# Residual block with two gated feed-forwards around a three-branch token mixer

A Trainium2 kernel in Tile, and a series of changes to it. Each change is traced through the code, then its result is given.

The kernel keeps 528 tokens in transposed layout, 1024 features as `KD = 8` blocks of 128 partitions, and runs a feed-forward, a mixer with Fourier, convolution and recurrent branches, and a second feed-forward. Most products split each operand into a high and a low float32r part and add three matmuls in PSUM. `unit` loads weights through the `ws`, `wh` and `wl` slots and accumulates over the blocks into `pb` or `pd` banks, which ScalarE or VectorE evict. Small work such as norm statistics runs as generators that `tick` and `drain` interleave with the matmuls. The framework inserts the semaphores from recorded tile accesses, and a tile takes its slot at its first write once an earlier tile has released it.

## The inputs

The reference program's inputs, by name, type and shape:

~~~text
x: float32 [1, 512, 1024]
meta_tokens: float32 [16, 1024]
norm_gains: float32 [1, 6, 1024]
ffn1_wi: float32 [1, 1024, 5632]
ffn1_wo: float32 [1, 2816, 1024]
ffn2_wi: float32 [1, 1024, 5632]
ffn2_wo: float32 [1, 2816, 1024]
w_in: float32 [1, 1024, 7184]
sconv_w: float32 [1, 3, 512]
dn_conv_w: float32 [1, 3, 1536]
dn_A_log: float32 [1, 2, 4]
dn_dt_bias: float32 [1, 2, 4]
dn_norm: float32 [1, 128]
w_fourier: float32 [1, 512, 1024]
w_sconv_out: float32 [1, 512, 1024]
w_dn_out: float32 [1, 512, 1024]
w_out: float32 [1, 1024, 1024]
~~~

## The kernel

This version passes the check below. Parts that the changes do not touch are left out, as marked.

~~~python
import math
from contextlib import ExitStack
import numpy as np
import concourse.bass as bass
import concourse.tile as tile
from concourse import bass_utils, mybir
F32 = mybir.dt.float32
F32R = mybir.dt.float32r
I32 = mybir.dt.int32
AF = mybir.ActivationFunctionType
ALU = mybir.AluOpType
PSUM = bass.MemoryType.PSUM
DRAM = bass.MemoryType.DRAM
P = 128
NM = 16
S = 512
L = S + NM
D = 1024
FF = 2816
KD = D // P
KF = FF // P
HN = L // 2
NH = 4
EPS = 1e-6
OUT = (P, KD * S)
WARM = 9
AHEAD = 150
AHEAD2 = 200
XF = 6.0
XAHEAD = 150
URGENT = 450
CHUNKS = (range(0, 4), range(4, 8), range(8, 12), range(12, 16), range(16, 19), range(19, 22))
NU = max(len(c) for c in CHUNKS)
FIRST = 4
XW = 5.0
KW = 9.0
QW = 12.0
AB = 3.0
KB = 5
SB0 = 4
SB1 = 5
FIN = 10.0
FV = 4.0
KN = 13.0
SC = 1.8
ZW = 14.0
F1 = 4.0
AB2 = 18.0
C0 = 8.0
C1 = 8.0
S0 = 1.4
S1 = 1.3
FW = 8.0
NFOLD = L // 2 + 1
NTAB = 266
_C = {}
_o = 0
for _n, _w in (("triF", 128), ("triB", 128), ("bones", 128),
               ("sel0", 128), ("sel1", 128), ("i64", 64), ("mF", 64), ("mB", 64), ("mrow", 1),
               ("epsc", 1), ("c64", 128), ("s64", 128)):
    _C[_n] = (_o, _w)
    _o += _w
NCONST = _o
def constants():
    c = np.zeros((P, NCONST), np.float32)
    def put(n, a):
        o, w = _C[n]
        c[:, o:o + w] = a
    i = np.arange(P)
    same = (i[:, None] // 64) == (i[None, :] // 64)
    put("triF", same & (i[:, None] <= i[None, :]))
    put("triB", same & (i[:, None] >= i[None, :]))
    put("bones", same)
    put("sel0", (i[:, None] < 64) & np.ones((1, P), bool))
    put("sel1", (i[:, None] >= 64) & np.ones((1, P), bool))
    q = np.arange(64)
    put("i64", (i[:, None] % 64) == q[None, :])
    put("mF", np.where((i[:, None] % 64) <= q[None, :], 0.0, -1e30))
    put("mB", np.where((i[:, None] % 64) >= q[None, :], 0.0, -1e30))
    put("mrow", (i < NM)[:, None])
    put("epsc", np.full((P, 1), EPS))
    ang = 2 * np.pi * (np.outer(q, q) % 64) / 64
    sc = 1.0 / math.sqrt(L * 64)
    for n, f in (("c64", np.cos(ang)), ("s64", np.sin(ang))):
        b = np.zeros((P, P))
        b[:64, :64] = f * sc
        b[64:, 64:] = f * sc
        put(n, b)
    n = np.arange(3 * P)
    k = np.arange(NTAB)
    a2 = 2 * np.pi * (np.outer(n, k) % L) / L
    live = (n < NFOLD)[:, None]
    tab = np.stack([np.cos(a2) * live, np.sin(a2) * live]).reshape(2, 3, P, NTAB)
    return c, np.ascontiguousarray(tab.transpose(2, 0, 1, 3), dtype=np.float32)
class Cols:
    def __init__(self, a, m, b, joined):
        self.u = slice(a, b)
        self.halves = (slice(a, m), slice(m, b))
        self.joined = joined
ALLC = Cols(0, HN, L, False)
NEAR = Cols(NM - 4, HN + 6, L, False)
REAL = Cols(NM, NM + S // 2, L, True)
class Out:
    def __init__(self, full, half):
        self.full, self.half = full, half
class Tensor:
    def __init__(self, nc):
        self.e, self.at = nc.tensor, 0.0
    def matmul(self, out, lhsT, rhs, **kw):
        n = 1
        for d in rhs.shape[1:]:
            n *= d
        m = 1
        for d in lhsT.shape[1:]:
            m *= d
        if rhs.dtype == F32R:
            self.at += max(0.107, n / 2400 + 0.0025)
        else:
            self.at += 4 * max(0.0535 * m / P, n / 2400)
        return self.e.matmul(out, lhsT, rhs, **kw)
    def transpose(self, *a):
        self.at += 0.109
        return self.e.transpose(*a)
class K:
    def __init__(self, tc, A, ctx):
        self.tc, self.nc, self.A = tc, tc.nc, A
        self.n = 0
        self.sides = []
        self.T = Tensor(tc.nc)
        e = ctx.enter_context
        self.cp = e(tc.tile_pool(name="cp", bufs=1))
        self.cp2 = e(tc.tile_pool(name="cp2", bufs=1, space=DRAM))
        self.xp = e(tc.tile_pool(name="xp", bufs=1))
        self.wp = e(tc.tile_pool(name="wp", bufs=5))
        self.tp = e(tc.tile_pool(name="tp", bufs=1))
        self.pb = e(tc.tile_pool(name="pb", bufs=4, space=PSUM))
        self.pd = e(tc.tile_pool(name="pd", bufs=4, space=PSUM))
    def uid(self, s):
        self.n += 1
        return f"{s}_{self.n}"
    def t(self, pool, tag, shape, dt=F32, bufs=None):
        kw = {} if bufs is None else {"bufs": bufs}
        return pool.tile(shape, dt, tag=tag, name=self.uid(tag), **kw)
    def big(self):
        return self.t(self.pb, "pb", [P, 512])
    def dnp(self):
        return self.t(self.pd, "pd", [P, 512])
    def c(self, n):
        o, w = _C[n]
        return self.const[:, o:o + w]
    def xtile(self, dt=F32R):
        return self.t(self.xp, "x", [P, KD, L], dt, 2)
    def htile(self):
        return self.t(self.xp, "h", [P, KD, L])
    def ytile(self, shape=None, dt=F32):
        return self.t(self.xp, "y", shape or [P, KD, HN], dt, 2)
    def small(self):
        return self.t(self.tp, "s", [P, HN], F32, 2)
    def side(self, gen, wait):
        self.sides.append([self.T.at + wait, gen])
    def tick(self):
        for s in list(self.sides):
            if s[0] <= self.T.at:
                w = next(s[1], None)
                if w is None:
                    self.sides.remove(s)
                else:
                    s[0] = self.T.at + w
    def drain_to(self, name):
        while any(g.__name__ == name for _, g in self.sides):
            self.T.at = max(self.T.at, min(s[0] for s in self.sides))
            self.tick()
    def drain(self):
        while self.sides:
            self.T.at = max(self.T.at, min(s[0] for s in self.sides))
            self.tick()
    def load(self, src, nk=KD, to=None):
        nc = self.nc
        src = src if isinstance(src, list) else [src]
        n = nk * len(src)
        with self.tc.high_priority(AHEAD):
            st = self.t(self.wp, "ws", [P, KD, P], F32, 2)
            h, l = to or (self.t(self.wp, "wh", [P, KD, P], F32R), self.t(self.wp, "wl", [P, KD, P], F32R))
            for i, a in enumerate(src):
                nc.sync.dma_start(st[:, i * nk:(i + 1) * nk], a)
            nc.scalar.copy(h[:, :n], st[:, :n])
            nc.vector.tensor_tensor(l[:, :n], st[:, :n], h[:, :n].bitcast(F32), op=ALU.subtract)
        return h, l
    def split(self, h, l, src):
        self.nc.scalar.copy(h, src)
        self.nc.vector.tensor_tensor(l, src, h.bitcast(F32), op=ALU.subtract)
    def mm(self, views, w, x, wk, xk, start, stop, onto=False):
        (h, l), (xh, xl) = w, x
        for i, (a, b) in enumerate(((h, xh), (h, xl), (l, xh))):
            for p, c in views:
                self.T.matmul(p, a[:, wk], b[:, xk, c], start=start and i == 0 and not onto, stop=stop and i == 2,
                              skip_group_check=onto)
    def outs(self, C, new=None):
# ... lines 199 to 204 left out
        return Out(v, v)
    def unit(self, src, x, C, nk=KD, new=None):
        w, o = self.load(src, nk), self.outs(C, new)
        for k in range(nk):
            if k:
                self.tick()
            self.mm(o.full, w, x, k, k, k == 0, k == nk - 1)
        return o
    def stat(self, parts):
        nc, T = self.nc, self.T
        w = parts[0][0].shape[1]
        n = -(-w // P)
        q = w // n
        m = n * len(parts)
        b = self.dnp()
        for i, (acc, _) in enumerate(parts):
            for j in range(n):
                T.matmul(b[:q, i * n + j:i * n + j + 1], acc[:, j * q:(j + 1) * q], self.ones[:, :1], start=True, stop=True)
        rt = self.t(self.tp, "rt", [P, 8])
        with self.tc.high_priority(URGENT):
            self.root(b[:q, :m], rt[:q, :m])
        yield 1.5
        for i, (_, dst) in enumerate(parts):
            b = self.dnp()
            for j in range(n):
                T.matmul(b[:, j * q:(j + 1) * q], rt[:q, i * n + j:i * n + j + 1].to_broadcast([q, P]), self.ident[:q, :q],
                         start=True, stop=True)
            with self.tc.high_priority(URGENT):
                nc.scalar.copy(dst, b[:, :w])
    def root(self, ps, dst):
        self.nc.scalar.activation(dst, ps, AF.Sqrt, bias=self.eps[:ps.shape[0]])
        self.nc.vector.reciprocal(dst, dst)
    def xstat(self, C, hT, rx, wait=XW, first=0):
        V, ACT = self.nc.vector, self.nc.scalar
        W = C.halves[0].stop - C.halves[0].start
# ... lines 240 to 249 left out
        def gen():
            yield from self.stat(parts)
            yield 0.0
        self.side(gen(), wait)
    def start_y(self, C):
        W = C.halves[0].stop - C.halves[0].start
        y = [self.ytile() for _ in range(2)]
        acc = [self.t(self.tp, "acc", [P, HN], F32, 2)[:, :W] for _ in range(2)]
        return y, acc
    def evict_y(self, *a, **kw):
        with self.tc.high_priority(URGENT):
            self.leave_y(*a, **kw)
    def leave_y(self, ya, m, ps, gain=None, table=KD - 2):
        y, acc = ya
        ACT, V = self.nc.scalar, self.nc.vector
# ... lines 265 to 276 left out
        if m == table:
            ACT.activation(self.junk, acc[0][:, :1], AF.Sqrt)
    def part(self, tile, x, c, w, first=None, ahead=None):
        m, flat = tile
        p = self.big()[:, :w]
        if first is not None:
            with self.tc.high_priority(AHEAD):
                self.nc.scalar.copy(p, first[:, m, :w])
        for i, (wt, a, b) in enumerate(flat):
            if ahead:
                ahead()
            self.mm([(p, c)], wt, x, a, b, i == 0, i == len(flat) - 1, first is not None)
        return p
    def start(self, xT, gpre, srcs):
        nc, T, C = self.nc, self.T, ALLC
        V, ACT = nc.vector, nc.scalar
# ... lines 293 to 319 left out
        for _ in range(WARM):
            T.matmul(warm[:, :P], self.ones, self.ones, start=True, stop=True)
        os = [self.outs(C), self.outs(C), self.outs(C, self.dnp)]
        order = [(j, k) for k in range(KB) for j in range(3)] + [(j, k) for j in range(3) for k in range(KB, KD)]
        for j, k in order:
            self.mm(os[j].full, ws[j][1:], x, k, k, k == 0, k == KD - 1)
        self.xstat(C, hT, rx)
        return hT, (x, os)
    def edge(self, C, hT, ya, gpost, gpre, tail, switch, nxt, keep=None):
        nc = self.nc
        V, ACT = nc.vector, nc.scalar
        W = C.halves[0].stop - C.halves[0].start
        r = self.t(self.tp, "r", [P, L])
        x = (self.xtile(), self.xtile())
        self.rx = rx = self.t(self.tp, "rx", [P, L])
        def step(i, k):
            c = C.halves[i]
            t = self.small()[:, :W]
            V.scalar_tensor_tensor(t, ya[0][i][:, k, :W], self.gains[:, gpost, k:k + 1], r[:, c],
                                   op0=ALU.mult, op1=ALU.mult)
            V.tensor_tensor(hT[:, k, c], hT[:, k, c], t, op=ALU.add)
            if keep is not None:
                nc.gpsimd.dma_start(keep[:, k, i * W:(i + 1) * W], hT[:, k, c])
            g = self.gains[:, gpre, k:k + 1]
            ACT.activation(x[0][:, k, c], hT[:, k, c], AF.Copy, scale=g)
            V.scalar_tensor_tensor(x[1][:, k, c], hT[:, k, c], g, x[0][:, k, c].bitcast(F32),
                                   op0=ALU.mult, op1=ALU.subtract)
        tiles, tx, tc, more = tail()
        if more:
            ws = [self.load(a) for a in nxt]
        for t in tiles:
            self.evict_y(ya, t[0], [(0, self.part(t, tx, tc[0], W, more and ya[0][0]))], table=KD - 2)
        post = [self.stat([(ya[1][i], r[:, C.halves[i]])]) for i in range(2)]
        def early():
            for _ in range(7 if more else 5):
                yield
            next(post[0])
            for _ in range(4):
                yield
            next(post[0], None)
            for k in range(3):
                step(0, k)
        e = early()
        for t in tiles:
            self.evict_y(ya, t[0], [(1, self.part(t, tx, tc[1], W, more and ya[0][1], lambda: next(e, None)))], table=-1)
        for k in range(3, KD):
            step(0, k)
        switch()
        if not more:
            ws = [self.load(a) for a in nxt]
        n = len(nxt)
        os = [self.outs(C, self.dnp if i == 2 else None) for i in range(n)]
        LAG = 2
        for i in range(KD + LAG):
            if i in (SB0, SB1):
                next(post[1], None)
            for j in range(n):
                k = i - (LAG if j >= 2 else 0)
                if 0 <= k < KD:
                    self.mm(os[j].half[:1], ws[j], x, k, k, k == 0, k == KD - 1)
        for k in range(KD):
            step(1, k)
            for j in range(n):
                self.mm(os[j].half[1:], ws[j], x, k, k, k == 0, k == KD - 1)
        self.xstat(C, hT, rx, *((XF, 60) if keep is not None else ()))
        return x, os
    def finish(self, hT, ya, tail, out):
        nc, T = self.nc, self.T
        V, ACT = nc.vector, nc.scalar
        W = S // 2
        cA, cB = REAL.halves
        y, acc = ya
        tiles, tx, tc, _ = tail()
        last = tiles[-1][0]
        outA = out[:, :KD * W].rearrange("p (k c) -> p k c", k=KD)
        outB = out[:, KD * W:].rearrange("p (t f) -> p t f", t=2)
        r = self.t(self.tp, "r", [P, L])
        rt = self.t(self.tp, "rt", [P, 8])
        two = lambda a: a.rearrange("p k l -> p (k l)")[:, :2 * D].rearrange("p (t f) -> p t f", t=2)
        hB, oB = two(self.xtile(F32)), two(self.xtile(F32))
        ident = self.ident
        yT = []
        for t in tiles:
            self.evict_y(ya, t[0], [(0, self.part(t, tx, tc[0], W, y[0]))], 5, -1)
        bs = []
        def early():
            for _ in range(7):
                yield
            st = self.stat([(acc[0], r[:, cA])])
            next(st)
            for _ in range(4):
                yield
            next(st, None)
            for k in range(KD):
                t = self.small()
                V.tensor_tensor(t[:, :W], y[0][:, k, :W], r[:, cA], op=ALU.mult)
                V.tensor_tensor(hT[:, k, cA], hT[:, k, cA], t[:, :W], op=ALU.add)
                (nc.sync if k % 2 else nc.scalar).dma_start(outA[:, k], hT[:, k, cA])
            for _ in range(2):
                yield
            for t in range(2):
                for f in range(2):
                    b = self.dnp()
                    for i in range(4):
                        T.transpose(b[:, i * P:(i + 1) * P],
                                    hT[:, 4 * f + i, cB.start + t * P:cB.start + (t + 1) * P], ident)
                        if i % 2:
                            yield
                    ACT.copy(hB[:, t, f * 512:(f + 1) * 512], b)
            bs.extend(self.big() for _ in range(2))
            yT.extend([self.dnp() for _ in range(2)] for _ in range(2))
            for m in range(last):
                for t in range(2):
                    T.transpose(yT[t][m // 4][:, (m % 4) * P:(m % 4 + 1) * P], y[1][:, m, t * P:(t + 1) * P], ident)
                if m % 2:
                    yield
            for t in range(2):
                T.matmul(bs[t][:, :1], acc[1][:, t * P:(t + 1) * P], self.ones[:, :1], start=True, stop=False)
# ... lines 438 to 456 left out
    def scaled(self, dst, o, off=0):
        for p, c in o.full:
            self.nc.vector.tensor_tensor(dst[:, c.start + off:c.stop + off], p, self.rx[:, c], op=ALU.mult)
    def raw(self, dst, o, off=0):
        for p, c in o.full:
            self.nc.scalar.copy(dst[:, c.start + off:c.stop + off], p)
    def open_ffn(self):
        ctx = ExitStack()
        self.gp = ctx.enter_context(self.tc.tile_pool(name=self.uid("gp"), bufs=1))
        return ctx
    def ev(self):
        return self.t(self.gp, "ev", [P, 2, L], F32, 2)
    def seven(self, hT, C, gpre):
        V, ACT = self.nc.vector, self.nc.scalar
        W = C.halves[0].stop - C.halves[0].start
# ... lines 472 to 477 left out
        X = {}
        def put(n, h, l, src):
            self.split(h, l, src)
            X[n] = (h, l)
# ... lines 482 to 497 left out
    def pair_load(self, w1, w2):
        nc = self.nc
        V = nc.vector
        out = {}
        with self.tc.high_priority(AHEAD2):
# ... lines 503 to 507 left out
            nc.sync.dma_start(fc[:, hi], w2[:, hi])
            def put(f, a, b, w=KD, tag="w", pool=self.wp, bufs=None):
                h = self.t(pool, tag + "h", [P, w, P], F32R, bufs)
                l = self.t(pool, tag + "l", [P, w, P], F32R, bufs)
                self.split(h, l, f[:, :w])
                for n, q in ((a, lo), (b, hi)):
                    if n:
                        out[n] = (h[:, q], l[:, q])
# ... lines 516 to 524 left out
    def ffn(self, pre, wi, wo, C, hT, gpre, again, gain=None):
        nc = self.nc
        V, ACT, T = nc.vector, nc.scalar, self.T
        x, os = pre
        u = C.u
        W = C.halves[0].stop - C.halves[0].start
        G = {}
# ... lines 532 to 539 left out
        def silu(a):
            ACT.activation(a[:, u], a[:, u], AF.Silu)
# ... lines 542 to 576 left out
        def second(ci, m, w, new=None):
            n = len(CHUNKS[ci])
            o = self.outs(C, new)
            def ks(r):
                for k in r:
                    self.mm(o.full, w, G[ci], (m % 2) * n + k, k, k == 0, k == n - 1)
            def evict():
                ps = [(i, p) for i, (p, _) in enumerate(o.half)]
                with urgent():
                    for i, p in ps:
                        y = ya[0][i][:, m, :W]
                        if ci:
                            V.tensor_tensor(y, y, p, op=ALU.add)
                        else:
                            ACT.copy(y, p)
            return ks, evict, n
        def double(ci, m, to=None):
            c = CHUNKS[ci]
            return self.load([wo[i][:, c.start:c.stop] for i in (m, m + 1)], len(c), to)
        ws = [double(0, m) for m in range(0, FIRST, 2)]
        with self.tc.high_priority(XAHEAD):
            rest()
        us = [second(0, m, ws[m // 2], self.dnp if m < 2 else None) for m in range(FIRST)]
        for ks, _, n in us:
            ks(range(n - 1))
        for ks, evict, n in us:
            ks([n - 1])
            evict()
        hx = self.t(self.xp, "h", [P, KD, L], F32R).rearrange("p k c -> p (k c)")
        room = [hx[:, i * D:(i + 1) * D].rearrange("p (k c) -> p k c", k=KD) for i in range(4)]
        line = [(0, m) for m in range(FIRST, KD)] + [(c, m) for c in range(1, len(CHUNKS) - 1) for m in range(KD)]
        ready = {}
        at = limit = 0
        acc = 0.0
        def fetch(i):
            if i < len(line) and i not in ready:
                ready[i] = double(*line[i], (room[i // 2 % 2], room[2 + i // 2 % 2]) if i else None)
        def whole():
            nonlocal at
            fetch(at // 2 * 2)
            ks, evict, n = second(*line[at], ready[at // 2 * 2])
            ks(range(n))
            evict()
            at += 1
            fetch(at // 2 * 2 + (at % 2) * 2)
        def slot(rate):
            nonlocal acc
            acc += rate
            while acc >= 0.999 and at < limit:
                acc -= 1.0
                whole()
        bank0, *bank1, bank2 = (self.dnp()[:, :W] for _ in range(4))
        def product(n, st, bank, start):
            (wh, wl), (xh, xl) = st.w[n], X[n]
            for k in range(4):
                for i, (p, q) in enumerate(((wh, xh), (wh, xl), (wl, xh))):
                    T.matmul(bank, p[:, k], q[:, k], start=start and k == 0 and i == 0, stop=k == 3 and i == 2,
                             skip_group_check=True)
        class Pair:
            pass
        def one(m):
            st = Pair()
            st.m, st.w = m, self.pair_load(wi[m], wi[KF + m])
            if m == CHUNKS[1].start:
                for b in (*bank1, bank2):
                    T.matmul(b, st.w[1][0][:, 0], X[1][0][:, 0], start=True, stop=True)
            st.b1 = bank1[m % 2]
            product(1, st, bank0, True)
# ... lines 645 to 647 left out
        def five(st):
            b4 = self.big()[:, :W]
            product(5, st, b4, True)
            st.p5 = self.t(self.gp, "p5", [P, HN], F32, 2)[:, :W]
            with urgent():
                ACT.copy(st.p5, b4)
        def two(st):
            product(2, st, bank0, False)
            st.ev = self.ev()
            with urgent():
                ACT.activation(st.ev[:, 0, :W], bank0, AF.Silu)
        def six(st):
            product(6, st, st.b1, False)
            with urgent():
                ACT.copy(bank2, st.b1)
# ... lines 663 to 669 left out
        def four(st):
            product(4, st, bank2, False)
            with urgent():
                ACT.activation(st.ev[:, 0, W:2 * W], bank2, AF.Silu, scale=-1.0)
                pair(st.m, st.ev[:, 0, :2 * W], st.ev[:, 1, :2 * W])
# ... lines 675 to 710 left out
        def tail():
            n = len(CHUNKS[fin])
            q = KD * P * 3 // 4
            h, l = (self.t(self.gp, i, [P, 3, 4, HN], F32R).rearrange("p a k c -> p (a k c)") for i in ("h3", "l3"))
            at = lambda a, i: a[:, i * q:(i + 1) * q].rearrange("p (k c) -> p k c", c=P)
            ws = [double(fin, m, (at(h, m // 2), at(l, m // 2))) for m in range(0, KD, 2)]
            return [(m, [(ws[m // 2], (m % 2) * n + k, k) for k in range(n)]) for m in range(KD)], G[fin], C.halves, True
        return hT, ya, tail
    def open_mixer(self):
        ctx = ExitStack()
        tc, nc, A = self.tc, self.nc, self.A
        mp = self.mp = ctx.enter_context(tc.tile_pool(name="mp", bufs=1))
        self.dr = ctx.enter_context(tc.tile_pool(name="dr", bufs=1, space=DRAM))
        self.dctx = ctx.enter_context(ExitStack())
        self.dp = self.dctx.enter_context(tc.tile_pool(name="dp", bufs=1))
        self.t3 = lambda: self.t(mp, "t3", [P, 530], F32, 6)
        self.t2 = lambda: self.t(mp, "t2", [P, 512], F32, 4)
        self.const = self.t(mp, "const", [P, NCONST])
        nc.sync.dma_start(self.const, A["const"])
        self.convw = self.t(mp, "convw", [P, 16, 3])
        nc.sync.dma_start(self.convw, A["convw"])
        self.dnpar = self.t(mp, "dnpar", [P, 17])
        nc.sync.dma_start(self.dnpar, A["dnpar"])
        return ctx
    def mixer(self, pre, hT):
        nc, A = self.nc, self.A
        x, os = pre
        self.x = x
        self.keep = self.t(self.dr, "keep", [P, KD, S])
        nc.sync.dma_start(self.keep, hT[:, :, NM:])
        self.tab = self.t(self.mp, "tabz", [P, 2, 3, NTAB])
        nc.sync.dma_start(self.tab, A["tab"])
        partial = self.htile()[:, :, :S]
        self.beta = None
        self.ssq = self.t(self.mp, "ssq", [P, 4, 4])
        st = self.dn_new(0)
        raws = [self.t3() for _ in range(3)]
        for b, o in zip(raws, os):
            self.raw(b, o, 1)
        o = self.unit(A["wab"], x, ALLC)
        o2 = self.unit(A["win"][17], x, NEAR)
        o3 = self.unit(A["win"][24], x, ALLC, new=self.dnp)
        self.drain()
        self.ab_in(o)
        q1 = self.t3()
        self.scaled(q1, o2, 1)
        for b in raws:
            v = b[:, 1:L + 1]
            nc.vector.tensor_tensor(v, v, self.rx, op=ALU.mult)
        ks = [self.qkv(st, 1, j, self.act(0, 1, j, raws[j])) for j in range(2)]
        v0 = self.t3()
        self.scaled(v0, o3, 1)
        self.rx2 = self.t(self.tp, "r", [P, L])
        nc.vector.tensor_tensor(self.rx2, self.rx, self.rx, op=ALU.mult)
        def front():
            kn = self.knorm(st, ks)
            yield next(kn)
            next(kn, None)
            self.qkv(st, 0, 0, self.act(0, 0, 0, raws[2]))
            yield F1
            self.qkv(st, 0, 1, self.act(0, 0, 1, q1))
            yield F1
            self.qkv(st, 2, 0, self.act(0, 2, 0, v0))
        self.side(front(), KW)
        sh, sl = self.ytile([P, 4, S], F32R), self.ytile([P, 4, S], F32R)
        self.sconv(0, sh, sl)
        self.qkv_unit(st, 2, 1)
        self.side(self.dn_core(st, S0), C0)
        for q in range(1, 4):
            self.sconv(q, sh, sl)
        self.branch(1, A["wsc"], (sh, sl), partial, True)
        kk = [self.pre(1, 1, j) for j in range(2)]
        qq = [self.pre(1, 0, j) for j in range(2)]
        self.drain()
        st = self.dn_new(1)
        self.side(self.knorm(st, [self.qkv(st, 1, j, kk[j]) for j in range(2)]), 0.0)
        for j in range(2):
            self.qkv(st, 0, j, qq[j])
        for j in range(2):
            self.qkv_unit(st, 2, j)
        self.side(self.dn_core(st, S1), C1)
        fh, fl = self.ytile([P, 4, S], F32R), self.ytile([P, 4, S], F32R)
        for q in range(4):
            o = self.unit(A["win"][q], x, ALLC)
            self.fold(q, o, fh, fl)
            self.tick()
        self.drain_to("fold")
        sz = self.t(self.mp, "tabz", [P, 4, S])
        for q in range(4):
            o = self.unit(A["win"][28 + q], x, REAL)
            nc.vector.tensor_tensor(sz[:, q], o.full[0][0], self.rx[:, NM:], op=ALU.mult)
            nc.scalar.activation(sz[:, q], sz[:, q], AF.Silu)
            self.tick()
        self.side(self.dn_finish(0, sz), 2.0)
        self.branch(0, A["wf"], (fh, fl), partial)
        dh, dl = self.ytile([P, 4, S], F32R), self.ytile([P, 4, S], F32R)
        def last():
# ... lines 808 to 812 left out
        def ready():
# ... lines 814 to 817 left out
            mm = self.dctx.enter_context(self.tc.tile_pool(name="mm", bufs=1))
# ... lines 819 to 823 left out
        CS = Cols(0, S // 2, S, True)
        NT = 3
# ... lines 826 to 831 left out
        def tail():
            ws = [(m, self.load(A["wout"][m])) for m in range(KD - NT, KD)]
            return [(m, [(w, k, k) for k in range(KD)]) for m, w in ws], (mh, ml), CS.halves, None
        return hT, ya, tail
    def branch(self, n, w, v, partial, first=False, last=None, ready=None):
# ... lines 837 to 844 left out
        def value(m, g, out):
# ... lines 846 to 850 left out
            if first:
                nc.vector.tensor_tensor(partial[:, m], g, ps, op=ALU.mult)
            else:
                nc.vector.tensor_tensor(g, g, ps, op=ALU.mult)
                nc.vector.tensor_tensor(partial[:, m], partial[:, m], g, op=ALU.add)
            if out is not None:
                self.split(out[0][:, m], out[1][:, m], partial[:, m])
            self.tick()
        if last:
            last()
        N = 4 if ready else 2
        gs = [gate(m) for m in range(N)]
        out = ready() if ready else None
        for m in range(KD):
            if m and m + N - 1 < KD:
                gs.append(gate(m + N - 1))
            value(m, gs[m], out)
        return out
    def fold(self, q, o, fh, fl):
        nc = self.nc
        H = L // 2
        rows = (P, P, NFOLD - 2 * P)
        u = self.t3()
        self.scaled(u, o)
        eo = self.t3()
        ue, uo = eo[:, :NFOLD], eo[:, NFOLD:2 * NFOLD]
        rev = u[:, L - 1:H:-1]
        nc.vector.tensor_tensor(ue[:, 1:H], u[:, 1:H], rev, op=ALU.add)
        nc.vector.tensor_tensor(uo[:, 1:H], u[:, 1:H], rev, op=ALU.subtract)
        nc.vector.tensor_copy(ue[:, 0:H + 1:H], u[:, 0:H + 1:H])
        nc.vector.memset(uo[:, 0:H + 1:H], 0.0)
        def fold():
            z = self.t(self.mp, "zfold", [P, 2, 3, P])
            for i, (src, tb) in enumerate(((ue, "c64"), (uo, "s64"))):
                pz = self.dnp()
                for a in range(3):
                    self.T.matmul(pz[:rows[a], a * P:(a + 1) * P], src[:, a * P:a * P + rows[a]],
                                     self.c(tb), start=True, stop=True)
                nc.scalar.copy(z[:, i, 0:2], pz[:, :2 * P].rearrange("p (a b) -> p a b", a=2))
                nc.scalar.copy(z[:rows[2], i, 2], pz[:rows[2], 2 * P:3 * P])
            yield FV
            pe, po = self.dnp(), self.dnp()
            for i, pp in ((1, po), (0, pe)):
                for a in range(3):
                    self.T.matmul(pp[:, :NTAB], z[:rows[a], i, a], self.tab[:rows[a], i, a],
                                     start=a == 0, stop=a == 2)
            so = self.t2()
            nc.scalar.copy(so[:, :NTAB], po[:, :NTAB])
            y = self.t2()
            nc.vector.tensor_tensor(y[:, 0:H + 1 - NM], pe[:, NM:H + 1], so[:, NM:H + 1], op=ALU.subtract)
            nc.vector.tensor_tensor(y[:, S - 1:H - NM:-1], pe[:, 1:H], so[:, 1:H], op=ALU.add)
            self.split(fh[:, q], fl[:, q], y)
        self.side(fold(), FW)
    def conv(self, dst, src, wi, n):
        nc = self.nc
        w = self.convw[:, wi]
        nc.scalar.activation(dst, src[:, 1:1 + n], AF.Copy, scale=w[:, 1:2])
        nc.vector.scalar_tensor_tensor(dst, src[:, 0:n], w[:, 0:1], dst, op0=ALU.mult, op1=ALU.add)
        nc.vector.scalar_tensor_tensor(dst, src[:, 2:2 + n], w[:, 2:3], dst, op0=ALU.mult, op1=ALU.add)
    def sconv(self, q, sh, sl):
        nc, A = self.nc, self.A
        ch = self.t3()
        nc.vector.memset(ch[:, L + 1:], 0.0)
        for p, c in self.unit(A["win"][8 + q], self.x, NEAR).full:
            nc.vector.tensor_tensor(ch[:, c.start + 1:c.stop + 1], p, self.rx2[:, c], op=ALU.mult)
        self.tick()
        for p, c in self.unit(A["win"][12 + q], self.x, NEAR).full:
            w = ch[:, c.start + 1:c.stop + 1]
            nc.vector.tensor_tensor(w, w, p, op=ALU.mult)
        self.tick()
        t = self.t2()
        self.conv(t, ch[:, NM:], q, S)
        nc.vector.tensor_tensor(t, t, self.rx[:, NM:], op=ALU.mult)
        o = self.unit(A["win"][4 + q], self.x, REAL)
        nc.vector.tensor_tensor(t, t, o.full[0][0], op=ALU.mult)
        self.split(sh[:, q], sl[:, q], t)
        self.tick()
    def ab_in(self, o):
        ab = self.t3()
        for p, c in o.full:
            self.nc.vector.tensor_tensor(ab[:16, c], p[:16], self.rx[:16, c], op=ALU.mult)
        self.side(self.ab(ab), AB)
    def ab(self, ab):
        nc = self.nc
        pt = self.dnp()
        for t in range(4):
            self.T.transpose(pt[:, t * 16:(t + 1) * 16], ab[:16, NM + t * P:NM + (t + 1) * P],
                                self.ident[:16, :16])
        self.T.transpose(pt[:16, 64:80], ab[:16, 0:16], self.ident[:16, :16])
        mp = self.mp
        W = [P, 4, 2, 5]
        be = self.t(mp, "be", [P, 88])
        beta, e = (be[:, i:i + 40].rearrange("p (h d t) -> p h d t", h=4, d=2) for i in (0, 40))
        ea = be[:, 80:]
        la = self.t(mp, "la", W)
        nc.gpsimd.memset(beta, 0.0)
        nc.gpsimd.memset(la, 0.0)
        for dst, o in ((beta, 0), (la, 8)):
            for r, ts in ((P, slice(0, 4)), (16, slice(4, 5))):
                for d in range(2):
                    src = pt[:r, 0:80].rearrange("p (t k) -> p k t", t=5)[:, o + 4 * d:o + 4 * d + 4, ts]
                    nc.vector.tensor_copy(dst[:r, :, d, ts], src)
        f = lambda a: a.rearrange("p h d t -> p (h d t)")
        b8 = lambda o: self.dnpar[:, o:o + 8].rearrange("p (h d) -> p h d", h=4)[:, :, :, None].to_broadcast(W)
        new = lambda n: self.t(mp, n, W)
        V, ACT = nc.vector, nc.scalar
        V.tensor_tensor(la, la, b8(8), op=ALU.add)
# ... lines 958 to 967 left out
        NT = 8
# ... lines 969 to 994 left out
    def dn_new(self, r):
        dp = self.dp
        return (r, self.t(dp, "kq", [P, 2, 8, P]), self.t(dp, "kn", [P, 2, 4, P]), self.t(dp, "vn", [P, 2, 4, P]),
                self.t(dp, "km", [32, 2, P]), self.t(dp, "vm", [32, 2, P]), self.t(dp, "kmT", [P, 2, 32]))
    def qkv_unit(self, st, kind, j):
        u = self.qkv(st, kind, j, self.pre(st[0], kind, j))
        self.tick()
        return u
    def pre(self, r, kind, j):
        o = self.unit(self.A["win"][16 + 4 * kind + 2 * r + j], self.x, NEAR if kind == 0 else ALLC)
        b = self.t3()
        self.scaled(b, o, 1)
        return self.act(r, kind, j, b)
    def act(self, r, kind, j, b):
        self.nc.vector.memset(b[:, 0:L + 2:L + 1], 0.0)
        u = self.t3()
        a = NM if kind == 0 else 0
        self.conv(u[:, a:L], b[:, a:], 4 + 4 * kind + 2 * r + j, L - a)
        self.nc.scalar.activation(u[:, a:L], u[:, a:L], AF.Silu)
        return u
    def qkv(self, st, kind, j, u):
        nc = self.nc
        V, ACT, T = nc.vector, nc.scalar, self.T
        r, kq, kn, vn, km, vm, kmT = st
        h = 2 * r + j
        ident = self.ident
        if kind == 1:
            um = self.t(self.mp, "um", [P, 32], F32, 4)
            V.memset(um[:, NM:], 0.0)
            V.tensor_copy(um[:, :NM], u[:, :NM])
            return u, um
        if kind == 0:
            for hf in range(2):
                ACT.copy(kq[:, j, hf::2, (1 - hf) * 64:(1 - hf) * 64 + 64],
                         u[:, NM:L].rearrange("p (t a i) -> p t a i", a=2, i=64)[:, :, hf])
            def gen():
                b = self.dnp()
                for t in range(4):
                    T.transpose(b[:, t * P:(t + 1) * P], u[:, NM + t * P:NM + (t + 1) * P], ident)
                self.sumsq(b, self.ssq[:, h])
                yield 0.0
            self.side(gen(), QW)
            return
        um = self.t(self.mp, "um", [P, 32], F32, 4)
        V.memset(um[:, NM:], 0.0)
        V.tensor_copy(um[:, :NM], u[:, :NM])
        def gen():
            bank, bm = self.dnp(), self.dnp()
            for i in range(4):
                T.transpose(bank[:, i * P:(i + 1) * P], u[:, NM + i * P:NM + (i + 1) * P], ident)
            T.transpose(bm[:32, :P], um, ident)
            ACT.copy(vn[:, j], bank.rearrange("p (t c) -> p t c", t=4))
            ACT.copy(vm[:, j], bm[:32, :P])
            yield 0.0
        self.side(gen(), QW)
    def knorm(self, st, ks):
        nc = self.nc
        V, ACT, T = nc.vector, nc.scalar, self.T
# ... lines 1053 to 1083 left out
    def sumsq(self, bank, ss):
        rows = ss.shape[0]
        for t in range(ss.shape[1]):
            sq = self.t(self.mp, "sq", [P, P], F32, 2)
            self.nc.scalar.activation(sq[:rows], bank[:, t * P:(t + 1) * P], AF.Square, accum_out=ss[:, t:t + 1])
    def rsqrt(self, dst, src, scale=1.0):
        V = self.nc.vector
# ... lines 1091 to 1099 left out
    def dn_core(self, st, slack):
# ... lines 1101 to 1103 left out
        V, ACT, T = nc.vector, nc.scalar, self.T
# ... lines 1105 to 1111 left out
        A_ = self.t(dp, "A", B4)
        E = self.t(dp, "EZ", B4)
# ... lines 1114 to 1153 left out
        G = [P, 16, 32]
# ... lines 1155 to 1194 left out
        Z = self.t(dp, "EZ", B4)
# ... lines 1196 to 1234 left out
        O = self.t(dp, "O", [P, 2, 4, P], F32, 2)
# ... lines 1236 to 1249 left out
        def decayed(s):
            for j, d in chains:
                hd, t = 2 * j + d, (s if d == 0 else 7 - s) // 2
                V.tensor_scalar(kd[:, (s // 2) % 2, hd], kn[:, j, t], ekl[:, hd, t:t + 1], None, op0=ALU.mult)
# ... lines 1254 to 1311 left out
    def dn_finish(self, r, sz):
        nc = self.nc
        V, ACT, T = nc.vector, nc.scalar, self.T
        O = self.dn_out[r]
# ... lines 1316 to 1339 left out
def body(tc, A):
    nc = tc.nc
    with ExitStack() as ctx:
# ... lines 1343 to 1355 left out
        for g in (1, 5):
            nc.vector.tensor_scalar(k.gains[:, g], k.gains[:, g], 0.5, None, op0=ALU.mult)
        hT, ya, tail = k.ffn(pre, wi, wo, ALLC, hT, 0, A["xT"])
        def to_mixer():
            nonlocal pools
            pools.close()
            pools = k.open_mixer()
        pre = k.edge(ALLC, hT, ya, 1, 2, tail, to_mixer, [A["win"][20], A["win"][21], A["win"][16]])
        hT, ya, tail = k.mixer(pre, hT)
        def to_ffn():
            nonlocal pools
            pools.close()
            pools = k.open_ffn()
        wi, wo = A["wi2"], A["wo2"]
        k.keep = k.t(k.cp2, "keep", [P, KD, S])
        pre = k.edge(REAL, hT, ya, 3, 4, tail, to_ffn, [wi[0], wi[KF], wi[1], wi[KF + 1]], k.keep)
        hT, ya, tail = k.ffn(pre, wi, wo, REAL, hT, 4, k.keep, 5)
        k.finish(hT, ya, tail, A["out"])
        pools.close()
def lay(w):
    k, m = w.shape
    return np.ascontiguousarray(w.reshape(k // P, P, m // P, P).transpose(2, 1, 0, 3))
def prep(i):
    i = {k: np.asarray(v) for k, v in i.items()}
    h = np.concatenate([i["meta_tokens"], i["x"][0]], 0)
    w = i["w_in"][0]
    wab = np.zeros((D, P), np.float32)
    wab[:, :16] = w[:, 4096:4112]
    const, tab = constants()
    taps = lambda a: a.T.reshape(-1, P, 3).transpose(1, 0, 2)
    hd = lambda a: np.broadcast_to(a.T.reshape(1, 8), (P, 8))
    return {
        "xT": np.ascontiguousarray(h.T.reshape(KD, P, L).transpose(1, 0, 2)),
        "gains": np.ascontiguousarray(i["norm_gains"][0].reshape(6, KD, P).transpose(2, 0, 1)),
        "const": const, "ident": np.eye(P, dtype=np.float32), "tab": tab,
        "wi1": lay(i["ffn1_wi"][0]), "wo1": lay(i["ffn1_wo"][0]),
        "wi2": lay(i["ffn2_wi"][0]), "wo2": lay(i["ffn2_wo"][0]),
        "win": lay(w[:, :4096]), "wab": lay(wab)[0], "wg": lay(w[:, 4112:]),
        "convw": np.ascontiguousarray(np.concatenate([taps(i["sconv_w"][0]), taps(i["dn_conv_w"][0])], 1)),
        "dnpar": np.ascontiguousarray(np.concatenate(
            [hd(i["dn_A_log"][0]), hd(i["dn_dt_bias"][0]), i["dn_norm"][0][:, None]], 1)),
        "wf": lay(i["w_fourier"][0]), "wsc": lay(i["w_sconv_out"][0]), "wdn": lay(i["w_dn_out"][0]),
        "wout": lay(i["w_out"][0]),
    }
def unlay(o):
    n = KD * S // 2
    a = o[:, :n].reshape(P, KD, S // 2).transpose(2, 1, 0).reshape(S // 2, D)
    b = o[:, n:].reshape(P, 2, D).transpose(1, 0, 2).reshape(S // 2, D)
    return np.ascontiguousarray(np.concatenate([a, b], 0)[None])
def kernel(**inputs):
    import concourse.bacc as _bacc
    nc = _bacc.Bacc("TRN2", target_bir_lowering=False, num_devices=1, dynamic_dma_scratch_size=1024)
    arrays, args = {}, {}
    for name, a in prep(inputs).items():
        arrays[f"in_{name}"] = a
        args[name] = nc.dram_tensor(f"in_{name}", a.shape, mybir.dt.from_np(a.dtype), kind="ExternalInput").ap()
    args["out"] = nc.dram_tensor("out_0", OUT, F32, kind="ExternalOutput").ap()
    with tile.TileContext(nc) as tc:
        body(tc, args)
    r = bass_utils.run_bass_kernel_spmd(nc, [arrays], core_ids=[0])
# ... lines 1416 to 1418 left out
~~~

## The check

Each version is built for the chip and then run in the instruction-level simulator with its race detector on. The run must end, and the outputs must be finite and agree with the reference within bounds. A version can fail by a data race (a PSUM bank conflict among them), a semaphore race, a deadlock, NaN or inf, wrong values, a read of memory that it has not written, or a refusal by the build. The simulator fills memory that was never written with NaN and refuses most reads of bytes that still belong to an earlier tile. Tile gives a tile its slot at its first write; tiles of one tag take their slots in the order in which the code first writes them, while other ready work may be reordered; a deadlock over slots is found when the kernel is built.

## Change 1, to the kernel above

~~~diff
--- before.py
+++ after.py
@@ -57,7 +57,7 @@
 _o = 0
 for _n, _w in (("triF", 128), ("triB", 128), ("bones", 128),
                ("sel0", 128), ("sel1", 128), ("i64", 64), ("mF", 64), ("mB", 64), ("mrow", 1),
-               ("epsc", 1), ("c64", 128), ("s64", 128)):
+               ("epsc", 1), ("c64", 128), ("s64", 128), ("i16", 16)):
     _C[_n] = (_o, _w)
     _o += _w
 NCONST = _o
@@ -75,6 +75,7 @@
     put("sel1", (i[:, None] >= 64) & np.ones((1, P), bool))
     q = np.arange(64)
     put("i64", (i[:, None] % 64) == q[None, :])
+    put("i16", (i[:, None] % 16) == np.arange(16)[None, :])
     put("mF", np.where((i[:, None] % 64) <= q[None, :], 0.0, -1e30))
     put("mB", np.where((i[:, None] % 64) >= q[None, :], 0.0, -1e30))
     put("mrow", (i < NM)[:, None])
@@ -747,11 +748,13 @@
         raws = [self.t3() for _ in range(3)]
         for b, o in zip(raws, os):
             self.raw(b, o, 1)
-        o = self.unit(A["wab"], x, ALLC)
         o2 = self.unit(A["win"][17], x, NEAR)
         o3 = self.unit(A["win"][24], x, ALLC, new=self.dnp)
+        o4 = self.unit(A["win"][8], x, NEAR)
+        ab = self.scalars(A["wab"], hT)
         self.drain()
-        self.ab_in(o)
+        nc.vector.tensor_tensor(ab[:, :L], ab[:, :L], self.rx, op=ALU.mult)
+        self.side(self.ab(ab), AB)
         q1 = self.t3()
         self.scaled(q1, o2, 1)
         for b in raws:
@@ -773,7 +776,7 @@
             self.qkv(st, 2, 0, self.act(0, 2, 0, v0))
         self.side(front(), KW)
         sh, sl = self.ytile([P, 4, S], F32R), self.ytile([P, 4, S], F32R)
-        self.sconv(0, sh, sl)
+        self.sconv(0, sh, sl, o4)
         self.qkv_unit(st, 2, 1)
         self.side(self.dn_core(st, S0), C0)
         for q in range(1, 4):
@@ -907,11 +910,11 @@
         nc.scalar.activation(dst, src[:, 1:1 + n], AF.Copy, scale=w[:, 1:2])
         nc.vector.scalar_tensor_tensor(dst, src[:, 0:n], w[:, 0:1], dst, op0=ALU.mult, op1=ALU.add)
         nc.vector.scalar_tensor_tensor(dst, src[:, 2:2 + n], w[:, 2:3], dst, op0=ALU.mult, op1=ALU.add)
-    def sconv(self, q, sh, sl):
+    def sconv(self, q, sh, sl, o=None):
         nc, A = self.nc, self.A
         ch = self.t3()
         nc.vector.memset(ch[:, L + 1:], 0.0)
-        for p, c in self.unit(A["win"][8 + q], self.x, NEAR).full:
+        for p, c in (o or self.unit(A["win"][8 + q], self.x, NEAR)).full:
             nc.vector.tensor_tensor(ch[:, c.start + 1:c.stop + 1], p, self.rx2[:, c], op=ALU.mult)
         self.tick()
         for p, c in self.unit(A["win"][12 + q], self.x, NEAR).full:
@@ -925,18 +928,31 @@
         nc.vector.tensor_tensor(t, t, o.full[0][0], op=ALU.mult)
         self.split(sh[:, q], sl[:, q], t)
         self.tick()
-    def ab_in(self, o):
+    def scalars(self, src, hT):
+        nc = self.nc
+        with self.tc.high_priority(AHEAD):
+            w = self.t(self.wp, "ws", [P, KD, P], F32, 2)[:, :, :16]
+            nc.sync.dma_start(w, src)
+            nc.vector.tensor_tensor(w, w, self.gains[:, 2, :, None].to_broadcast([P, KD, 16]), op=ALU.mult)
+            bs = [self.dnp() for _ in range(2)]
+            for b in bs:
+                nc.vector.memset(b[:, :HN], 0.0)
+        for b, c in zip(bs, ALLC.halves):
+            for k in range(2):
+                for g in range(4):
+                    self.T.matmul(b[32 * g:32 * g + 16, :HN], w[:, 2 * g + k], hT[:, 2 * g + k, c],
+                                  start=False, stop=k == 1, skip_group_check=True)
         ab = self.t3()
-        for p, c in o.full:
-            self.nc.vector.tensor_tensor(ab[:16, c], p[:16], self.rx[:16, c], op=ALU.mult)
-        self.side(self.ab(ab), AB)
+        for b, c in zip(bs, ALLC.halves):
+            nc.scalar.copy(ab[:, c], b[:, :HN])
+        return ab
     def ab(self, ab):
         nc = self.nc
         pt = self.dnp()
         for t in range(4):
-            self.T.transpose(pt[:, t * 16:(t + 1) * 16], ab[:16, NM + t * P:NM + (t + 1) * P],
-                                self.ident[:16, :16])
-        self.T.transpose(pt[:16, 64:80], ab[:16, 0:16], self.ident[:16, :16])
+            self.T.matmul(pt[:, t * 16:(t + 1) * 16], ab[:, NM + t * P:NM + (t + 1) * P], self.c("i16"),
+                          start=True, stop=True)
+        self.T.matmul(pt[:16, 64:80], ab[:, 0:16], self.c("i16"), start=True, stop=True)
         mp = self.mp
         W = [P, 4, 2, 5]
         be = self.t(mp, "be", [P, 88])
@@ -1379,8 +1395,6 @@
     i = {k: np.asarray(v) for k, v in i.items()}
     h = np.concatenate([i["meta_tokens"], i["x"][0]], 0)
     w = i["w_in"][0]
-    wab = np.zeros((D, P), np.float32)
-    wab[:, :16] = w[:, 4096:4112]
     const, tab = constants()
     taps = lambda a: a.T.reshape(-1, P, 3).transpose(1, 0, 2)
     hd = lambda a: np.broadcast_to(a.T.reshape(1, 8), (P, 8))
@@ -1390,7 +1404,7 @@
         "const": const, "ident": np.eye(P, dtype=np.float32), "tab": tab,
         "wi1": lay(i["ffn1_wi"][0]), "wo1": lay(i["ffn1_wo"][0]),
         "wi2": lay(i["ffn2_wi"][0]), "wo2": lay(i["ffn2_wo"][0]),
-        "win": lay(w[:, :4096]), "wab": lay(wab)[0], "wg": lay(w[:, 4112:]),
+        "win": lay(w[:, :4096]), "wab": np.ascontiguousarray(w[:, 4096:4112].reshape(KD, P, 16).transpose(1, 0, 2)), "wg": lay(w[:, 4112:]),
         "convw": np.ascontiguousarray(np.concatenate([taps(i["sconv_w"][0]), taps(i["dn_conv_w"][0])], 1)),
         "dnpar": np.ascontiguousarray(np.concatenate(
             [hd(i["dn_A_log"][0]), hd(i["dn_dt_bias"][0]), i["dn_norm"][0][:, None]], 1)),
~~~

The change computes the `wab` projection in `scalars` with fp32 matmuls from `hT` into four partition groups of two zeroed banks, sums the groups through `i16` in `ab`, and computes `o4` early for `sconv`. Two things are to be checked: whether the `start=False` matmuls add only onto zeros or their own partial sums, and whether the `pb` and `pd` slots suffice until `self.rx` is ready.

`nc.vector.memset(b[:, :HN], 0.0)` zeroes 264 columns on all 128 partitions, and the matmuls on the same tile are ordered behind it. Group `g` writes partitions 32g to 32g+15, its own quadrant. The Trainium skill, page "PSUM — Partial Sum Buffer", says that a matmul without `first_mm` adds where the written bit is set and overwrites where it is clear. For `k == 0` both give the bare product; for `k == 1` the bit is set and the product is added. Rows 32g+16 to 32g+31 stay zero, so `i16` sums exactly the four partial rows, all eight blocks.

`NEAR` spans 516 columns and `ALLC` 528, so each product needs two 512-column banks. After `raw` copies `os` out without `rx`, `o2` and `o4` fill the four `pb` slots and `o3` two of `pd`. The other two `pd` slots serve `stat` and `bs`. `nc.scalar.copy(ab[:, c], b[:, :HN])` and the reads in `stat` release them without `rx`, so `self.drain()` completes `rx`, and `scaled` and `sconv` free the rest.

Verdict: it passes the check.

Result: the version passed the check.

## Change 2, on top of change 1

~~~diff
--- before.py
+++ after.py
@@ -741,7 +741,6 @@
         nc.sync.dma_start(self.keep, hT[:, :, NM:])
         self.tab = self.t(self.mp, "tabz", [P, 2, 3, NTAB])
         nc.sync.dma_start(self.tab, A["tab"])
-        partial = self.htile()[:, :, :S]
         self.beta = None
         self.ssq = self.t(self.mp, "ssq", [P, 4, 4])
         st = self.dn_new(0)
@@ -752,6 +751,7 @@
         o3 = self.unit(A["win"][24], x, ALLC, new=self.dnp)
         o4 = self.unit(A["win"][8], x, NEAR)
         ab = self.scalars(A["wab"], hT)
+        partial = self.htile()[:, :, :S]
         self.drain()
         nc.vector.tensor_tensor(ab[:, :L], ab[:, :L], self.rx, op=ALU.mult)
         self.side(self.ab(ab), AB)
@@ -950,9 +950,9 @@
         nc = self.nc
         pt = self.dnp()
         for t in range(4):
-            self.T.matmul(pt[:, t * 16:(t + 1) * 16], ab[:, NM + t * P:NM + (t + 1) * P], self.c("i16"),
-                          start=True, stop=True)
-        self.T.matmul(pt[:16, 64:80], ab[:, 0:16], self.c("i16"), start=True, stop=True)
+            self.T.transpose(pt[:, t * 16:(t + 1) * 16], ab[:16, NM + t * P:NM + (t + 1) * P],
+                                self.ident[:16, :16])
+        self.T.transpose(pt[:16, 64:80], ab[:16, 0:16], self.ident[:16, :16])
         mp = self.mp
         W = [P, 4, 2, 5]
         be = self.t(mp, "be", [P, 88])
~~~

The change moves the `htile()` call for `partial` below `scalars`, and `ab` again transposes rows 0 to 15 of the `ab` tile instead of multiplying all its rows by `i16`. Two things are to be checked: whether those 16 rows hold the complete sum over all `KD` blocks, and whether `hT` keeps its slot until `scalars` has read it.

`scalars` issues `self.T.matmul(b[32 * g:32 * g + 16, :HN], w[:, 2 * g + k], hT[:, 2 * g + k, c],` for `g` 0 to 3 and `k` 0 and 1. Partitions 0 to 15 receive only `g = 0`, that is blocks 0 and 1. Blocks 2 to 7 go to the partitions from 32, 64 and 96. The copy into `ab[:, c]` and the multiply by `self.rx` both work row by row. The transposes read `ab[:16, ...]`, so `pt` holds the sum over 256 of the 1024 features; the other three partial sums are dropped.

`hT` sits in the single `h` slot. The new `partial` takes that slot only at its first write in `branch`, `nc.vector.tensor_tensor(partial[:, m], g, ps, op=ALU.mult)`, after the matmuls of `scalars` have released `hT`. That place holds.

The first one does not. `for dst, o in ((beta, 0), (la, 8))` copies the truncated sums into `beta` and `la`, so both per-token scalars of the recurrent branch are finite but wrong for every token.

Verdict: it gives wrong values.

Result: the version gave wrong values.

~~~text
output 0 (1, 512, 1024): relative error 1.625e-01 (under 2e-2 is asked for); farthest at (0, 166, 311): -2.370238780975342 for -0.47244006395339966
~~~

## Change 3, to the kernel above

~~~diff
--- before.py
+++ after.py
@@ -52,7 +52,9 @@
 S1 = 1.3
 FW = 8.0
 NFOLD = L // 2 + 1
-NTAB = 266
+NLEFT = 9
+NPAR = 134
+NTAB = 2 * NPAR
 _C = {}
 _o = 0
 for _n, _w in (("triF", 128), ("triB", 128), ("bones", 128),
@@ -86,12 +88,17 @@
         b[:64, :64] = f * sc
         b[64:, 64:] = f * sc
         put(n, b)
-    n = np.arange(3 * P)
     k = np.arange(NTAB)
-    a2 = 2 * np.pi * (np.outer(n, k) % L) / L
-    live = (n < NFOLD)[:, None]
-    tab = np.stack([np.cos(a2) * live, np.sin(a2) * live]).reshape(2, 3, P, NTAB)
-    return c, np.ascontiguousarray(tab.transpose(2, 0, 1, 3), dtype=np.float32)
+    tab = np.zeros((P, 2, 2 * NTAB), np.float64)
+    for i, f in enumerate((np.cos, np.sin)):
+        t = f(2 * np.pi * (np.outer(np.arange(L // 4 + 1), k) % L) / L)
+        par = (i, 1 - i)
+        for j in range(2):
+            tab[:, i, j * NPAR:(j + 1) * NPAR] = t[:P, par[j]::2]
+        for r in range(NLEFT):
+            j = 0 if r < 5 else 1
+            tab[r, i, NTAB + j * NPAR:NTAB + (j + 1) * NPAR] = t[P + r - 5 * j, par[j]::2]
+    return c, np.ascontiguousarray(tab, dtype=np.float32)
 class Cols:
     def __init__(self, a, m, b, joined):
         self.u = slice(a, b)
@@ -348,7 +355,7 @@
         if more:
             ws = [self.load(a) for a in nxt]
         for t in tiles:
-            self.evict_y(ya, t[0], [(0, self.part(t, tx, tc[0], W, more and ya[0][0]))], table=KD - 2)
+            self.evict_y(ya, t[0], [(0, self.part(t, tx, tc[0], W, more and ya[0][0]))], table=tiles[1][0] if more else -1)
         post = [self.stat([(ya[1][i], r[:, C.halves[i]])]) for i in range(2)]
         def early():
             for _ in range(7 if more else 5):
@@ -400,7 +407,7 @@
         ident = self.ident
         yT = []
         for t in tiles:
-            self.evict_y(ya, t[0], [(0, self.part(t, tx, tc[0], W, y[0]))], 5, -1)
+            self.evict_y(ya, t[0], [(0, self.part(t, tx, tc[0], W, y[0]))], 5, 1)
         bs = []
         def early():
             for _ in range(7):
@@ -610,7 +617,7 @@
         acc = 0.0
         def fetch(i):
             if i < len(line) and i not in ready:
-                ready[i] = double(*line[i], (room[i // 2 % 2], room[2 + i // 2 % 2]) if i else None)
+                ready[i] = double(*line[i], (room[i // 2 % 2], room[2 + i // 2 % 2]) if i > 2 else None)
         def whole():
             nonlocal at
             fetch(at // 2 * 2)
@@ -738,7 +745,7 @@
         self.x = x
         self.keep = self.t(self.dr, "keep", [P, KD, S])
         nc.sync.dma_start(self.keep, hT[:, :, NM:])
-        self.tab = self.t(self.mp, "tabz", [P, 2, 3, NTAB])
+        self.tab = self.t(self.mp, "tabz", [P, 2, 2 * NTAB])
         nc.sync.dma_start(self.tab, A["tab"])
         partial = self.htile()[:, :, :S]
         self.beta = None
@@ -869,7 +876,8 @@
     def fold(self, q, o, fh, fl):
         nc = self.nc
         H = L // 2
-        rows = (P, P, NFOLD - 2 * P)
+        cols = (0, P + NLEFT, P)
+        Q = H // 2
         u = self.t3()
         self.scaled(u, o)
         eo = self.t3()
@@ -879,21 +887,27 @@
         nc.vector.tensor_tensor(uo[:, 1:H], u[:, 1:H], rev, op=ALU.subtract)
         nc.vector.tensor_copy(ue[:, 0:H + 1:H], u[:, 0:H + 1:H])
         nc.vector.memset(uo[:, 0:H + 1:H], 0.0)
+        ab = self.t3()
+        two = lambda a: a[:, :2 * NFOLD].rearrange("p (i n) -> p i n", i=2)
+        e2, a2 = two(eo), two(ab)
+        nc.vector.tensor_tensor(a2[:, :, 0:Q], e2[:, :, 0:Q], e2[:, :, H:Q:-1], op=ALU.add)
+        nc.vector.tensor_copy(a2[:, :, Q:Q + 1], e2[:, :, Q:Q + 1])
+        nc.vector.tensor_tensor(a2[:, :, Q + 1:Q + 5], e2[:, :, P:Q], e2[:, :, H - P:Q:-1], op=ALU.subtract)
+        nc.vector.tensor_tensor(a2[:, :, Q + 5:], e2[:, :, 0:P], e2[:, :, H:H - P:-1], op=ALU.subtract)
         def fold():
             z = self.t(self.mp, "zfold", [P, 2, 3, P])
-            for i, (src, tb) in enumerate(((ue, "c64"), (uo, "s64"))):
+            for i, (src, tb) in enumerate(((a2[:, 0], "c64"), (a2[:, 1], "s64"))):
                 pz = self.dnp()
                 for a in range(3):
-                    self.T.matmul(pz[:rows[a], a * P:(a + 1) * P], src[:, a * P:a * P + rows[a]],
-                                     self.c(tb), start=True, stop=True)
-                nc.scalar.copy(z[:, i, 0:2], pz[:, :2 * P].rearrange("p (a b) -> p a b", a=2))
-                nc.scalar.copy(z[:rows[2], i, 2], pz[:rows[2], 2 * P:3 * P])
+                    self.T.matmul(pz[:, a * P:(a + 1) * P], src[:, cols[a]:cols[a] + P], self.c(tb), start=True, stop=True)
+                nc.scalar.copy(z[:, i], pz[:, :3 * P].rearrange("p (a b) -> p a b", a=3))
             yield FV
             pe, po = self.dnp(), self.dnp()
             for i, pp in ((1, po), (0, pe)):
-                for a in range(3):
-                    self.T.matmul(pp[:, :NTAB], z[:rows[a], i, a], self.tab[:rows[a], i, a],
-                                     start=a == 0, stop=a == 2)
+                for a in range(2):
+                    for w, o in ((a, 0), (2, NTAB)):
+                        self.T.matmul(pp[:, (a + i) % 2:NTAB:2], z[:, i, w], self.tab[:, i, o + a * NPAR:o + (a + 1) * NPAR],
+                                      start=a == 0 and w == 0, stop=a == 1 and w == 2, skip_group_check=True)
             so = self.t2()
             nc.scalar.copy(so[:, :NTAB], po[:, :NTAB])
             y = self.t2()
~~~

The change splits the transform in `fold` by output parity with smaller tables, moves the dummy `Sqrt` activations, and sends one more `double` load to the `wp` buffers. Two things are to be checked: whether the interleaved column groups in `pe` and `po` accumulate correctly under one `start` per bank, and whether `acc[0]` has been written when the dummy `Sqrt` reads it.

With H = 264 and Q = 132, the cosine at H−n is (−1)^k times that at n, and the sine is −(−1)^k times it. `a2` holds sums for n 0 to 132, then differences for n 128 to 131, then for n 0 to 127; `cols` picks columns 0, 137 and 128. In `tab`, sums carry parity `i`, differences `1 - i`, and leftover rows from 9 on are zero; `(a + i) % 2` selects the matching 134 columns. By the Trainium skill, page "PSUM — Partial Sum Buffer", `first_mm` clears the bank's bits and a strided output sets only its own columns. So `w == 2` adds, the first `a == 1` matmul overwrites clear columns, and the last adds.

`leave_y` serves one tile per call, and the `Sqrt` is its last statement. `table` is 1 in `finish` and for the `ffn` tail, the second of eight calls; the `mixer` tail gets -1. `finish` feeds `acc[1]` to a `stop=False` matmul after the tiles below `last`, so `acc` is a running sum. The read is ordered behind its writes. The load for `i == 2` takes one of the five `wh` and one of the five `wl` slots, and the matmuls on it release them. In `fold`, `u` and `eo` are read before the side is queued, so of each call's three `t3` tiles only `ab` waits for the side.

Verdict: it passes the check.

Result: the version passed the check.

## Change 4, on top of change 3

~~~diff
--- before.py
+++ after.py
@@ -617,7 +617,7 @@
         acc = 0.0
         def fetch(i):
             if i < len(line) and i not in ready:
-                ready[i] = double(*line[i], (room[i // 2 % 2], room[2 + i // 2 % 2]) if i > 2 else None)
+                ready[i] = double(*line[i], (room[i // 2 % 2], room[2 + i // 2 % 2]) if i else None)
         def whole():
             nonlocal at
             fetch(at // 2 * 2)
~~~

The change makes `fetch` place the load for `i == 2` in `room[1]` and `room[3]` of `hx` again, instead of in fresh `wh` and `wl` tiles. Two things are to be checked: whether every read of the earlier `h` tile can finish before the first write of `hx`, and whether each room is rewritten only after the matmuls on its previous weights.

The `xp` pool has `bufs=1`, so the `h` tag has one slot. `hx` takes it at its first write, the `double` for `i == 2`, after every accessor of the earlier tile. `seven` takes that earlier tile and its `put` forms the operands `X`; `rest()` is called before the line that creates `hx`. `hx` itself holds only weights. Apart from the subtract in `load`, its readers are the matmuls of `second` on `G[ci]`, whose sums go to `ya[0]`. Forming `X` from the earlier tile needs none of those sums, so the wait for the slot closes no circle.

The four rooms are 1024 columns each, 4096 of the 4224 in `hx`. Load 2 takes rooms 1 and 3, load 4 takes 0 and 2, load 6 takes 1 and 3 again. `whole` calls `fetch(6)` when `at` becomes 5. The matmuls on load 2 ran with `at` 2 and 3, so they stand earlier in the code, and the copy and subtract of load 6 are ordered behind these reads.

Verdict: it passes the check.

Result: the version passed the check.
